# A change to a kernel

A Trainium2 kernel in Tile. Each change is traced through the code before it is run; then its result is given, and at the end why.

## The inputs

From the reference program:

~~~python
D_MODEL = 2048
BATCH = 1
SEQ = 256
DEPTH = 2
GRID_W = 64
CTX_LEN = 256
N_MIXERS = 3
EXPAND = 2
D_BRANCH = EXPAND * D_MODEL
FNET_GROUPS = 16
FNET_GROUP_DIM = D_BRANCH // FNET_GROUPS
ATTN_HEAD_DIM = 64
ATTN_Q_HEADS = D_BRANCH // ATTN_HEAD_DIM
ATTN_KV_HEADS = 8
ATTN_GROUP = ATTN_Q_HEADS // ATTN_KV_HEADS
WINDOW = 128
ATTN_BLOCK = 128
ROPE_BASE = 10000.0
GMLP_CHUNK = 128
GMLP_GROUPS = 16
GMLP_GROUP_DIM = D_BRANCH // GMLP_GROUPS
EPS = 1e-6
NEG_INF = -1e30
kernel_name = 'hybrid_fnet_swa_gmlp_prefix_dit'
_drawn_inputs = setup_inputs
def setup_inputs(seed: int = 0) -> dict:
    key = jax.random.key(seed)
    ks = jax.random.split(key, 18)
    n_of = [len(range(m, DEPTH, N_MIXERS)) for m in range(N_MIXERS)]
    kvw2 = 2 * ATTN_KV_HEADS * ATTN_HEAD_DIM
    def nrm(k, shape, s):
        return jax.random.normal(k, shape, jnp.float32) * s
    return {
        'x': nrm(ks[0], (BATCH, SEQ, D_MODEL), 1.0),
        'c': nrm(ks[1], (BATCH, D_MODEL), 1.0),
        'ctx': nrm(ks[2], (BATCH, CTX_LEN, D_MODEL), 1.0),
        'c_ctx': nrm(ks[3], (D_MODEL,), 1.0),
        'norm_g': 1.0 + nrm(ks[4], (DEPTH, D_MODEL), 0.02),
        'ada_w': nrm(ks[5], (DEPTH, D_MODEL, 3 * D_MODEL), 0.5 * D_MODEL ** -0.5),
        'ada_b': nrm(ks[6], (DEPTH, 3 * D_MODEL), 0.02),
        'w_out': nrm(ks[7], (DEPTH, D_BRANCH, D_MODEL), D_BRANCH ** -0.5),
        'fnet_w_in': nrm(ks[8], (n_of[0], D_MODEL, 2 * D_BRANCH), D_MODEL ** -0.5),
        'fnet_w_mix': nrm(ks[9], (n_of[0], FNET_GROUPS, FNET_GROUP_DIM, FNET_GROUP_DIM), FNET_GROUP_DIM ** -0.5),
        'attn_w_in': nrm(ks[10], (n_of[1], D_MODEL, 2 * D_BRANCH + kvw2), D_MODEL ** -0.5),
        'attn_sink': nrm(ks[11], (n_of[1], ATTN_Q_HEADS), 0.5),
        'gmlp_w_in': nrm(ks[12], (n_of[2], D_MODEL, 3 * D_BRANCH), D_MODEL ** -0.5),
        'gmlp_w_s': nrm(ks[13], (n_of[2], GMLP_GROUPS, GMLP_CHUNK, GMLP_CHUNK), GMLP_CHUNK ** -0.5),
        'gmlp_b_s': 1.0 + nrm(ks[14], (n_of[2], GMLP_GROUPS, GMLP_CHUNK), 0.02),
        'gmlp_ln_g': 1.0 + nrm(ks[15], (n_of[2], D_BRANCH), 0.02),
        'gmlp_ln_b': nrm(ks[16], (n_of[2], D_BRANCH), 0.02),
        'final_g': 1.0 + nrm(ks[17], (D_MODEL,), 0.02),
    }
def setup_inputs(seed=0):
    import zlib
    import numpy as np
    out = dict(_drawn_inputs(seed))
    spreads = {}
    factors = {'ctx': 4.084, 'norm_g': 8.0, 'ada_b': 4.499, 'attn_sink': 8.0, 'final_g': 2.823}
    for name, (base, spread) in spreads.items():
        noise = np.random.default_rng([zlib.crc32(name.encode()), seed]).standard_normal(out[name].shape)
        drawn = base * np.exp(spread * noise) if base else spread * noise
        out[name] = __import__('jax').numpy.asarray(drawn.astype(out[name].dtype))
    for name, factor in factors.items():
        out[name] = (out[name] * factor).astype(out[name].dtype)
    return out
~~~

## The kernel

This version passes the check below. Parts that the changes do not touch are left out, as marked.

~~~python
from contextlib import ExitStack, contextmanager, nullcontext
import numpy as np
import concourse.bass as bass
import concourse.tile as tile
from concourse import bass_isa, mybir
from concourse._compat import with_exitstack
from concourse.masks import make_identity
F32 = mybir.dt.float32
F32R = mybir.dt.float32r
F16 = mybir.dt.float16
BF16 = mybir.dt.bfloat16
AF = mybir.ActivationFunctionType
ALU = mybir.AluOpType
AX = mybir.AxisListType
P = 128
D = 2048
KT = D // P
DB = 4096
NB = DB // P
# ... lines 20 to 26 left out
def tile_dit(ctx: ExitStack, tc: tile.TileContext, a: dict, out: bass.AP):
    nc = tc.nc
    V, S, PE, GP = nc.vector, nc.scalar, nc.tensor, nc.gpsimd
    const = ctx.enter_context(tc.tile_pool(name="const", bufs=1))
    rawp = ctx.enter_context(tc.tile_pool(name="raw", bufs=3))
    wsp = ctx.enter_context(tc.tile_pool(name="ws", bufs=6))
    actp = ctx.enter_context(tc.tile_pool(name="act", bufs=33))
    pp = ctx.enter_context(tc.tile_pool(name="ps", bufs=8, space=bass.MemoryType.PSUM))
    dram = ctx.enter_context(tc.tile_pool(name="dram", bufs=1, space=bass.MemoryType.DRAM))
    def psum():
        return pp.tile([P, 512], F32, tag="ps", name="ps")
    def raw(src, q=None):
        t = rawp.tile([P, D], F32, tag="raw", name="raw")
        n = src.shape[-1]
        last_dma[0] = (q or nc.sync).dma_start(t[:, :n], src).ins
        return t
    last_dma = [None]
    def act(dt=F32, n=512):
        return actp.tile([P, n], dt, tag="act", name="act")
# ... lines 46 to 50 left out
    def split(h, l, src, eng=V):
        last_cast[0] = S.copy(h, src).ins
        last_sub[0] = eng.tensor_tensor(l, src, h.bitcast(F32), op=ALU.subtract).ins
    def half_split(t, i):
        h = wsp.tile([P, 1024], F32R, tag="ws", name="wh")
        l = wsp.tile([P, 1024], F32R, tag="ws", name="wl")
        split(h, l, t[:, i * 1024 : (i + 1) * 1024])
        return h, l
    def ws_split(t):
        return [half_split(t, i) for i in range(2)]
    def mm3(o, wh, wl, xh, xl, start, stop):
        PE.matmul(o, wh, xh, start=start, stop=False)
        PE.matmul(o, wh, xl, start=False, stop=False)
        return PE.matmul(o, wl, xh, start=False, stop=stop).ins
    def rsqrt(pool, src, w, tag, ahead=None, high=None):
# ... lines 66 to 68 left out
        if ahead is None:
            V.tensor_scalar(v, src, 1.0 / D, EPS, op0=ALU.mult, op1=ALU.add)
        else:
            V.tensor_scalar(v, ahead, 1.0 / D, EPS, op0=ALU.mult, op1=ALU.add)
            V.scalar_tensor_tensor(v, src, 1.0 / D, v, op0=ALU.mult, op1=ALU.add).ins
        pow_end[0] = GP.tensor_tensor(r, v, mhalf[:, 0:w], op=ALU.pow).ins
        V.tensor_tensor(t, r, r, op=ALU.mult)
        V.scalar_tensor_tensor(t, t, -0.5, v, op0=ALU.mult, op1=ALU.mult)
        if high is not None:
            V.scalar_tensor_tensor(high, t, 1.5, r, op0=ALU.add, op1=ALU.mult)
        V.scalar_tensor_tensor(r, t, 1.5, r, op0=ALU.add, op1=ALU.mult)
# ... lines 80 to 87 left out
    def bcast_rows(r4, dst):
        o = psum()
# ... lines 90 to 92 left out
    gs0 = const.tile([P, KT, 2], F32, name="gs0")
    sh0 = const.tile([P, KT, 2], F32, name="sh0")
    gt0 = const.tile([P, KT, 2], F32, name="gt0")
    gs1 = const.tile([P, KT, 2], F32, name="gs1")
    sh1 = const.tile([P, KT, 2], F32, name="sh1")
    gt1 = const.tile([P, KT, 1], F32, name="gt1")
    cc = cload("cc", [P, KT, 2], nc.sync)
    adab = cload("adab", [P, 2, 3, KT, 2], nc.scalar)
    ng = cload("ng", [P, 2, KT, 2], nc.scalar)
    S.activation(cc, cc, AF.Silu)
    fold_end = [None]
    def load_uh(g, kh, ld=raw, *until):
        return ld(a["wu"][g, kh], *until)[:, : 8 * 2 * 127].rearrange("p (k s c) -> p k s c", k=8, s=2)
    def fold_uh(v, g, kh):
        m = wsp.tile([P, 8, 127], F32, tag="ws", name="wm")
        fold_end[0] = V.tensor_tensor(m, v[:, :, 0, :], v[:, :, 1, :], op=ALU.subtract).ins
# ... lines 109 to 116 left out
            nc.gpsimd.dma_start(out=v[:, :, 0, :], in_=b, accum_op=ALU.add)
        return v[:, :, 0, :], m
    def split_part(nm, t):
        l = wfp.tile([P, 8, 127], F32R, tag="wf", name=f"w{nm}l")
        h = wfp.tile([P, 8, 127], F32R, tag="wf", name=f"w{nm}h")
        split(h, l, t)
        return h, l
    def split_uh(v, m):
        return {"m": split_part("m", m), "p": split_part("p", v)}
    lay0 = ctx.enter_context(ExitStack())
    adap = lay0.enter_context(tc.tile_pool(name="ada", bufs=1))
    def small(tag, dt=F32, bufs=4):
        return adap.tile([P, 1], dt, tag=tag, name=tag, bufs=bufs)
    def squares(dump, src, col, scale=1.0):
        sq_ins[0] = S.activation(dump, src, AF.Square, scale=scale, accum_out=col).ins
    def total(col):
        tot = small("tot")
        GP.partition_all_reduce(tot, col, P, bass_isa.ReduceOp.add)
        return tot
    def scale(tot, down=None, bufs=6):
        u, d = small("up", bufs=bufs), small("dn", bufs=bufs)
        V.tensor_scalar(u.bitcast(I32), tot.bitcast(I32), -0.5, float(204 << 23), op0=ALU.mult, op1=ALU.add)
        V.reciprocal(d, u)
        if down is not None:
            S.activation(d, d, AF.Copy, scale=down)
        return u, d
    sq_ins = [None]
    def split16(h, l, src, up):
        last_cast[0] = S.activation(h, src, AF.Copy, scale=up).ins
        last_sub[0] = V.scalar_tensor_tensor(l, src, up, h, op0=ALU.mult, op1=ALU.subtract).ins
    def half16():
        return wsp.tile([P, D], F16, tag="ws", name="w16")
    r_bc = adap.tile([P, 512], F32, name="r_bc")
    c32 = adap.tile([P, KT, 32], F32, name="c32")
    GP.memset(c32, 0.0)
    V.tensor_copy(c32[:, :, 0:2], cc)
    hx = []
    us = ctx.enter_context(ExitStack())
    sta = ctx.enter_context(ExitStack())
    std = ctx.enter_context(ExitStack())
    sx = sta.enter_context(tc.tile_pool(name="sx", reuse_waits="tile", bufs=1))
    with tc.tile_pool(name="st", reuse_waits="tile", bufs=1, side="right") as st:
        xn = [sx.tile([P, D], F32, name=f"xn{t}") for t in range(4)]
# ... lines 160 to 163 left out
        f0 = st.tile([P, KT, 2], F32, name="f0")
        sh16 = st.tile([P, KT, 2], F32, name="sh16")
        dump = st.tile([P, D], F32, tag="raw2", name="dump", bufs=2)
        sxd = std.enter_context(tc.tile_pool(name="sxd", reuse_waits="tile", bufs=1, side="right"))
# ... lines 168 to 171 left out
        for t in range(4):
# ... lines 173 to 175 left out
            V.tensor_scalar(dh[:, t], dm[:, t % 2], rr[:, t : t + 1], None, op0=ALU.mult)
            V.scalar_tensor_tensor(dl[:, t], dm[:, t % 2], rr[:, t : t + 1], dh[:, t].bitcast(F32), op0=ALU.mult, op1=ALU.subtract)
        ring = [["raw", -1] for _ in range(3)] + [["raw2", -1], ["raw2", 0]] + [["raw3", -1] for _ in range(2)]
        def raw_st(src, until, slots=7, kind=None):
            slot = min([r for r in ring[:slots] if kind in (None, r[0])], key=lambda r: r[1])
            slot[1] = until
            if slot[0] == "raw":
                return raw(src)
            t = (st if slot[0] == "raw2" else sxd).tile([P, D], F32, tag=slot[0], name=slot[0], bufs=2)
            nc.sync.dma_start(t[:, : src.shape[-1]], src)
# ... lines 186 to 188 left out
        def pe_next():
            with tc.issue_after(pe_end[0]) if pe_end[0] else nullcontext():
# ... lines 191 to 194 left out
        def ada_tile(i):
            nb, which, kg = i // 8, 1 - i // 4 % 2, i % 4
            t = raw_st(a["awp"][which, nb, kg], i / 2)
            if kg == 0:
                oa[0] = psum()
            for j in range(4):
                with pe_next():
                    r = PE.matmul(oa[0][j * 32 : (j + 1) * 32, :], c32[:, kg * 4 + j, :], t[:, j * 512 : (j + 1) * 512], start=kg == 0, stop=kg == 3)
            pe_end[0] = r.ins
        def ada_rows():
            rows = st.tile([P, 512], F32, tag="rows", name="rows")
            rows_end[0] = S.copy(rows, oa[0]).ins
            return rows
        def ada_fin(nb, which, rows):
            o2 = psum()
# ... lines 210 to 212 left out
            pe_end[0] = r.ins
            kq = slice(nb * 4, nb * 4 + 4)
            dst = (sh0, gs0)[which][:, kq, :]
            V.tensor_reduce(dst, o2.rearrange("p (a j s) -> p a s j", a=4, j=4)[:, :, 0:2, :], axis=AX.X, op=ALU.add)
            V.tensor_tensor(dst, dst, adab[:, 0, which, kq], op=ALU.add)
            if which:
                V.scalar_tensor_tensor(dst, dst, 1.0, ng[:, 0, kq], op0=ALU.add, op1=ALU.mult)
        def fix_f0(nb):
            kq = slice(nb * 4, nb * 4 + 4)
            V.tensor_scalar(sh16[:, kq], sh0[:, kq], 16.0, None, op0=ALU.mult)
            V.tensor_tensor(f0[:, kq], f0[:, kq], gs0[:, kq], op=ALU.mult)
            V.tensor_tensor(f0[:, kq], f0[:, kq], sh16[:, kq], op=ALU.add)
            for k in range(nb * 4, nb * 4 + 4):
                h, l = hx[k]
                V.tensor_copy(h[:, :, 0], f0[:, k, :])
                f0_end[0] = V.tensor_tensor(l[:, :, 0], f0[:, k, :], h[:, :, 0].bitcast(F32), op=ALU.subtract).ins
        xs, od = {}, {}
        def x_split(nb, ss_=(0, 1)):
            for s in ss_:
                hl = [wsp.tile([P, 1024], F32R, tag="ws", name=n_) for n_ in ("xh", "xl")]
                for t in range(2):
                    h, l = (w[:, t * 512 : (t + 1) * 512] for w in hl)
                    x = xn[s * 2 + t][:, nb * 512 : (nb + 1) * 512]
                    if nb:
                        split(h, l, x)
# ... lines 238 to 241 left out
        def dft_unit(k, ss_=(0, 1)):
            nb, j = k // 4, k % 4
            if k not in od:
                od[k] = psum()
            q = slice(j * P, (j + 1) * P)
# ... lines 247 to 271 left out
        def u_step(g, nm, k):
# ... lines 273 to 281 left out
            wh, wl = wu[g][k // 8][nm]
# ... lines 283 to 291 left out
        for g, nm, k in (
            (0, "m", 0), (0, "p", 0), (0, "m", 4), (1, "m", 0), (0, "p", 4), (1, "p", 0), (1, "m", 4), (0, "s", 0), (1, "p", 4), (0, "s", 4),
            (0, "m", 8), (1, "m", 8), (0, "p", 8), (1, "p", 8), (0, "s", 8), (2, "m", 0), (2, "m", 4), (0, "m", 12), (1, "m", 12),
            (2, "m", 8), (2, "m", 12), (2, "p", 0), (2, "p", 4), (2, "p", 8), (0, "p", 12), (0, "s", 12), (1, "p", 12), (2, "p", 12),
        ):
            fill += [(g, nm, k + i) for i in range(4)]
        def fill_pe(n):
            for _ in range(n):
                g, nm, k = fill.pop(0)
# ... lines 301 to 355 left out
        wfp = us.enter_context(tc.tile_pool(name="wfp", reuse_waits="tile", bufs=8))
# ... lines 357 to 367 left out
        ua = us.enter_context(tc.tile_pool(name="ua", reuse_waits="tile", bufs=2))
# ... lines 369 to 398 left out
        mk = cload("mk", [96, G], nc.scalar, adap)
        wsr = wsp.tile([P, 512], F32, tag="ws", name="wsr")
        nc.scalar.dma_start(wsr, a["wsp"])
        ada_fin(*pend.pop())
        fix_f0(1)
        with tc.issue_after(rows_end[0]), tc.issue_after(f0_end[0]):
# ... lines 405 to 408 left out
        with tc.issue_after(last_sub[0]):
# ... lines 410 to 412 left out
        split(ch, cl, cst)
        spw = wsp.tile([P, 1024], F32R, tag="ws", name="spw")
        sph, spl = spw[:, 0:512], spw[:, 512:1024]
        split(sph, spl, wsr)
# ... lines 417 to 426 left out
        with pe_next(), tc.issue_after(f0_end[0]):
# ... lines 428 to 430 left out
        with tc.issue_after(scale_end[0]):
# ... lines 432 to 436 left out
        with tc.issue_after(scale_act[0]):
# ... lines 438 to 445 left out
        with tc.issue_after(f0_end[0]):
            wu[1][1]["p"] = split_part("p", raws[1, 1][0])
        def split_ws(nm, t):
            l = wsp.tile([P, 8, 127], F32R, tag="ws", name=f"w{nm}l")
            h = wsp.tile([P, 8, 127], F32R, tag="ws", name=f"w{nm}h")
            split(h, l, t)
            return h, l
        def fold_2(kh, nm):
            v = v2[kh]
            if nm == "p":
# ... lines 456 to 458 left out
            fold_end[0] = V.tensor_tensor(m, v[:, :, 0, :], v[:, :, 1, :], op=ALU.subtract).ins
# ... lines 460 to 467 left out
        with tc.issue_after(f0_end[0]):
            m2 = fold_2(0, "m")
        ada_tile(27)
        v2.append(load_uh(2, 1, raw_st, 20, 5, "raw2"))
        rows = ada_rows()
        with tc.issue_after(rows_end[0]):
            wu[2][0]["m"] = split_ws("m", m2)
        fill_pe(2)
        with tc.issue_after(fold_end[0]):
            ada_fin(3, 1, rows)
        for k in range(12, KT):
            with tc.issue_after(last_sub[0]):
# ... lines 480 to 483 left out
        with tc.issue_after(scale_end[0]):
            m2 = fold_2(1, "m")
        with tc.issue_after(fold_end[0]):
            fold_2(0, "p")
        wu[2][1]["m"] = split_ws("m", m2)
        with tc.issue_after(last_sub[0]):
            fold_2(1, "p")
        fill_pe(6)
        ada_tile(30)
        fill_pe(4)
        ada_tile(31)
        rows = ada_rows()
        for kh in range(2):
            wu[2][kh]["p"] = split_part("p", v2[kh][:, :, 0, :])
        fill_pe(4)
        ada_fin(3, 0, rows)
        fix_f0(3)
        fill_pe(len(fill))
    w4 = adap.tile([P, 4], F32, name="w4")
    hsc = adap.tile([P, 2, KT, 2], F32, name="hsc")
    hq = [small("hq") for _ in range(3)]
    squares(hsc[:, 0], gs0, hq[0], 64.0)
    squares(hsc[:, 1], sh0, hq[1], 1.5)
    V.tensor_tensor(hq[2], hq[0], hq[1], op=ALU.add)
    hup, hdn = scale(total(hq[2]))
    V.tensor_scalar(hsc[:, 0], gs0, hup, None, op0=ALU.mult)
    V.tensor_scalar(hsc[:, 1], sh0, hup, None, op0=ALU.mult)
    fd = [dram.tile([P, 512], F32, name=f"fd{b}") for b in range(NB)]
    up = us.enter_context(tc.tile_pool(name="up", reuse_waits="tile", bufs=2))
    ft_end = [None] * 3
    evacs = []
    @contextmanager
    def after_evac(g):
        with tc.issue_after(evacs[g][0]), tc.issue_after(evacs[g][1]):
            yield
    asp = up.tile([96, 2, 130], F32R, name="asp", bufs=1)
    for g in range(G):
        if g == 2:
            mix0 = ft_end[0]
        if g == 3:
            with tc.issue_after(f0_end[0]):
                f3 = [fold_uh(load_uh(g, kh), g, kh) for kh in range(2)]
            w = [split_uh(*f3[0]), {"m": split_part("m", f3[1][1])}]
            with tc.issue_after(ft_end[0]), tc.issue_after(ft_end[2]):
                w[1]["p"] = split_part("p", f3[1][0])
            mix1 = ft_end[0]
        elif g == 4:
            w = []
            for kh in range(2):
                with tc.issue_after((mix0, mix1)[kh]):
                    v, m = fold_uh(load_uh(g, kh), g, kh)
                    w.append({"m": split_part("m", m)})
                    if kh == 0:
                        w[0]["p"] = split_part("p", v)
        elif g > 4:
            with tc.issue_after(evacs[g - 2][1]):
                f3 = [fold_uh(load_uh(g, kh), g, kh) for kh in range(2)]
            w = [{"m": split_part("m", f3[0][1])}]
            v = f3[1][0]
        else:
            w = wu[g]
        if g == 0:
            am = []
            for i in range(2):
                mh = up.tile([P, 2, P], F32R, name=f"mh{i}", bufs=1)
                ml = up.tile([P, 2, P], F32R, name=f"ml{i}", bufs=1)
                for z in (mh, ml):
                    S.activation(z[:, :, 0], ident[:, 0:2], AF.Copy, scale=0.0)
                am.append((mh, ml))
        if g == 1:
            pqh, pql, sp = m1
        elif g > 2:
            pqh, pql, sp = load_m(g)
        if g == 13:
            w1 = small("w1", bufs=1)
            V.tensor_reduce(w1, w4, axis=AX.X, op=ALU.add)
            u4, d4 = scale(total(w1), hdn)
        if 8 <= g < 12:
            t = raw(a["wz0"][g - 8])
            squares(t, t, w4[:, g - 8 : g - 7])
        if g > 4:
            with tc.issue_after(m_end[2]):
                w.append({"m": split_part("m", f3[1][1])})
                w[0]["p"] = split_part("p", f3[0][0])
        if g > 3:
            with after_evac(g - 1), tc.issue_after(m_end[0]), tc.issue_after(m_end[1]):
                w[1]["p"] = split_part("p", v)
        oa = {} if g > 2 else ou[g]
        def part(xs, ks=range(KT)):
            for nm, c0, c1 in xs:
                if nm not in oa:
                    oa[nm] = psum()[0:127, 0 : 2 * (c1 - c0)].rearrange("p (s j) -> p s j", s=2)
            for k in ks:
                for nm, c0, c1 in xs:
                    wh, wl = w[k // 8][nm]
                    h, l = hx[k]
                    r = mm3(oa[nm], wh[:, k % 8, :], wl[:, k % 8, :], h[:, :, c0:c1], l[:, :, c0:c1], k == 0, k == KT - 1)
            return r
        if g == 2:
            with tc.issue_after(f0_end[0]), tc.issue_after(pe_end[0]):
# ... lines 584 to 586 left out
        elif g == G - 1:
            part(parts, range(2))
            mix()
            part(parts, range(2, KT))
        if g == 0:
            ov = ou[0]["s"]
            S.copy(asp[0:32], ov)
            asp_end = [S.copy(asp[64:96], ov).ins]
            pqh, pql, sp = m0
            asp_end.append(V.tensor_tensor(asp[32:64], ov, asp[0:32].bitcast(F32), op=ALU.subtract).ins)
        mh, ml = am[g % 2]
        split(mh[0:127, :, 1:128], ml[0:127, :, 1:128], oa["m"][:, :, 1:128])
# ... lines 599 to 602 left out
        ph = up.tile([127, 2, 130], F32R, tag="aph", name="aph")
        pl = up.tile([127, 2, 130], F32R, tag="apl", name="apl")
        split(ph, pl, oa["p"])
        evacs.append((last_cast[0], last_sub[0]))
        def mix(g=g, mh=mh, ml=ml, ph=ph, pl=pl, pqh=pqh, pql=pql, sp=sp):
            for db in range(2):
                q = slice(db * P, (db + 1) * P)
                q2 = slice(GD + db * P, GD + (db + 1) * P)
                gs_ = psum()
                gv = gs_[:, 0:256].rearrange("p (s j) -> p s j", s=2)
                mm3(gv, pqh[0:127, q2], pql[0:127, q2], mh[0:127], ml[0:127], True, True)
                gc = psum()
                gcv = gc[:, 0:260].rearrange("p (s j) -> p s j", s=2)
                PE.matmul(gcv, sp[:, q], asp, start=True, stop=False)
                mm3(gcv, pqh[0:127, q], pql[0:127, q], ph, pl, False, True)
                gsb = up.tile([P, 2, P], F32, tag="gsb", name="gsb")
                S.copy(gsb, gv)
                ft = up.tile([P, 2, N], F32, tag="ft", name="ft")
                V.tensor_tensor(ft[:, :, 0:128], gcv[:, :, 0:128], gsb, op=ALU.subtract)
                ft_end[0] = V.tensor_tensor(ft[:, :, 129:256], gcv[:, :, 1:128], gsb[:, :, 1:128], op=ALU.add).ins
                if g == G - 3:
                    ft_end[1] = ft_end[0]
                ft_end[2] = S.copy(ft[:, :, 128:129], gcv[:, :, 128:129]).ins
                (nc.gpsimd if 0 < g < G - 2 else nc.scalar).dma_start(fd[g * 2 + db], ft.rearrange("p s j -> p (s j)"))
# ... lines 627 to 629 left out
    def ada_done(i):
        layer, which, dst = ((0, 2, gt0), (1, 1, gs1), (1, 0, sh1), (1, 2, gt1))[i]
# ... lines 632 to 634 left out
        if (layer, which) == (1, 1):
            V.scalar_tensor_tensor(dst, dst, 1.0, ng[:, 1], op0=ALU.add, op1=ALU.mult)
    def ada_jobs():
        for pieces in ((0,), (1, 2, 3)):
            for kh in range(2):
                cb = adap.tile([P, 2, 1024], F32, tag="cb", name="cb")
                with tc.issue_after(hs_end[2]):
                    nc.gpsimd.dma_start(cb, a["crow"][:, kh].broadcast_to([P, 2, 1024]))
                with tc.issue_after(hs_end[1]):
                    S.activation(cb, cb, AF.Silu)
                for i in pieces:
                    for fg in range(8):
                        w = ada_raw(a["adw"][i, kh, fg])
                        for f in range(2):
                            wf = w[:, f * 1024 : f * 1024 + 1024]
                            for s in range(2 if i < 3 else 1):
                                V.tensor_tensor_reduce(junk, wf, cb[:, s], 1.0, 0.0, ALU.mult, ALU.add, acc[:, i, kh, fg * 2 + f, s : s + 1])
                        if kh == 1 and fg == 7:
                            ada_done(i)
                        yield
        while True:
            yield
    ada = ada_jobs()
# ... lines 658 to 670 stand in the diff
            hl = act(F16, 1024)
            for s in range(2):
                q = slice(s * N, (s + 1) * N)
                t, h, l = xt[:, q], hl[:, q], hl[:, 512 + s * N : 512 + (s + 1) * N]
                with tc.issue_after(ft_end[1]):
                    V.scalar_tensor_tensor(t, t, hsc[:, 0, k, s : s + 1], r_bc[:, q], op0=ALU.mult, op1=ALU.mult)
# ... lines 677 to 800 stand in the diff
        o = psum()
        for j in range(4):
            PE.transpose(o[:, j * P : (j + 1) * P], x1[c * 4 + j][:, tb * P : (tb + 1) * P], ident)
# ... lines 804 to 812 stand in the diff
    r4h = const.tile([P, 4], F32R, name="r4h")
    r4l = const.tile([P, 4], F32R, name="r4l")
    r4 = rsqrt(const, ssum[1], 4, "q", ssum[0], r4h)
    V.tensor_tensor(r4l, r4, r4h.bitcast(F32), op=ALU.subtract)
    r_bc1 = act()
    with tc.issue_after(st_end[0]):
        o = psum()
        PE.transpose(o[0:KT, 0:P], gt1.rearrange("p k s -> p (k s)"), ident)
        gr = const.tile([KT, P], F32, name="gr")
        S.copy(gr, o[0:KT, 0:P])
        with tc.issue_after(pow_end[0]):
            nc.gpsimd.dma_start(gated.rearrange("o (k p) -> (o k) p", p=P), gr)
        for c, tb in ((0, 0), (0, 1), (1, 0), (1, 1), (2, 0)):
            x1_turn(tb, c)
    r_ps = [psum()[:, 0:N] for _ in range(2)]
    for t in range(4):
        for i, rp in enumerate((r4h, r4l)):
            bc_end = PE.matmul(r_ps[t // 2][:, t % 2 * P : (t % 2 + 1) * P], rp[:, t : t + 1].broadcast_to([P, P]), identr, start=i == 0 and t % 2 == 0, stop=i == 1 and t % 2 == 1).ins
    with tc.issue_after(bc_end):
        x1_turn(1, 2)
    lay0.close()
    l1c = ctx.enter_context(tc.tile_pool(name="l1c", reuse_waits="tile", bufs=1))
# ... lines 835 to 838 left out
    V.tensor_scalar(nsink, sink, -1.0, None, op0=ALU.mult)
    V.tensor_scalar(sink, sink, -float(np.log(PS)), None, op0=ALU.add)
    def roped(dst, src, tb, pool, tag="rt", eng=V):
        t2 = pool.tile([P, 512], F32, tag=tag, name="rt")
        sv = src.rearrange("p (h d) -> p h d", d=64)
        eng.tensor_tensor(dst.rearrange("p (h d) -> p h d", d=64), sv, rope[:, 0, tb, :].unsqueeze(1).broadcast_to([P, 8, 64]), op=ALU.mult)
        s4 = src.rearrange("p (h a t i) -> p h a t i", a=2, t=2, i=16)
        t4 = t2.rearrange("p (h a t i) -> p h a t i", a=2, t=2, i=16)
        sn = rope[:, 1, tb, :].rearrange("p (a t i) -> p a t i", a=2, t=2)
        for t in range(2):
            eng.tensor_tensor(t4[:, :, :, t, :], s4[:, :, :, 1 - t, :], sn[:, :, t, :].unsqueeze(1).broadcast_to([P, 8, 2, 16]), op=ALU.mult)
        eng.tensor_tensor(dst, dst, t2, op=ALU.add)
    with tc.tile_pool(name="h1", reuse_waits="tile", bufs=16) as h1p:
# ... lines 852 to 854 left out
        with tc.tile_pool(name="kvp", reuse_waits="tile", bufs=2) as kvp:
            hc1 = []
            oner = kvp.tile([P, P], F32R, name="oner", bufs=1)
            S.activation(oner, ident, AF.Identity, bias=1.0, scale=0.0)
            for k in range(KT):
# ... lines 860 to 862 left out
                for s, h in ((0, hx), (1, hc)):
                    q = slice(s * N, (s + 1) * N)
                    V.scalar_tensor_tensor(t[:, q], x1[k][:, q], gs1[:, k, s : s + 1], r_bc1[:, q] if k else r_ps[s], op0=ALU.mult, op1=ALU.mult)
                    a_ = S.activation(h[:, 0:N], t[:, q], AF.Identity, bias=sh1[:, k, s : s + 1]).ins
                    if s == 0:
                        a_end = a_
                    e = V.scalar_tensor_tensor(h[:, N : 2 * N], t[:, q], sh1[:, k, s : s + 1], h[:, 0:N].bitcast(F32), op0=ALU.add, op1=ALU.subtract).ins
                if k == 0:
                    h_end = [e] + [S.copy(r_bc1[:, i * N : (i + 1) * N], r_ps[i]) for i in range(2)]
                    with tc.issue_after(bc_end), tc.issue_after(a_end):
                        x1_turn(0, 3)
                        x1_turn(1, 3)
                hx1.append(hx)
                hc1.append(hc)
            o = [[psum() for _ in range(2)] for _ in range(4)]
            for kg in range(8):
                with tc.issue_after(h_end[0]), tc.issue_after(sq_end[0]):
                    w = ws_split(raw(a["wkv"][kg])) if kg else [w0, half_split(wr, 1)]
                for j in range(2):
                    k = kg * 2 + j
                    wh, wl = w[j]
                    for tb in range(4):
                        h = (hx1, hc1)[tb // 2][k]
                        c = (tb % 2) * P
                        for kv in range(2):
                            q = slice(kv * 512, (kv + 1) * 512)
                            mm3(o[tb][kv], h[:, c : c + P], h[:, N + c : N + c + P], wh[:, q], wl[:, q], k == 0, k == KT - 1)
            kr = []
            for tb in range(4):
# ... lines 892 to 894 left out
                vs.append((t, ab))
# ... lines 896 to 900 left out
                kr.append(t)
            l1 = psum()
            for tb in range(4):
                PE.matmul(l1, oner, vs[tb][1], start=tb == 0, stop=tb == 3)
            l1s, up_, ex = act(), act(), act(I32)
            V.tensor_scalar(l1s, l1, 2.0**-96, None, op0=ALU.max)
            V.tensor_scalar(ex, l1s.bitcast(I32), 23, None, op0=ALU.logical_shift_right)
            V.tensor_scalar(up_.bitcast(I32), ex, -1.0, 268.0, op0=ALU.mult, op1=ALU.add)
            V.tensor_scalar(up_.bitcast(I32), up_.bitcast(I32), 23, None, op0=ALU.logical_shift_left)
            V.tensor_scalar(ex, ex, -30.0, None, op0=ALU.add)
            dn = [actp.tile([P, 4, 2, 64], F32, tag="act", name="dn") for _ in range(2)]
            for i in range(2):
                V.tensor_scalar(dn[i].bitcast(I32), ex[:, i * N : (i + 1) * N].rearrange("p (h d) -> p h d", d=64).unsqueeze(2).broadcast_to([P, 4, 2, 64]), 23, None, op0=ALU.logical_shift_left)
            for tb in range(4):
                t = vs[tb][0]
                va = actp.tile([P, 8, P], F16, tag="act", name="v")
                tv = t.rearrange("p (h d) -> p h d", d=64)
                V.tensor_tensor(t, t, up_, op=ALU.mult)
                S.copy(va[:, :, 0:64], tv)
                GP.tensor_tensor(va[:, :, 64:128], tv, va[:, :, 0:64], op=ALU.subtract)
                v01.append(va)
# ... lines 922 to 924 left out
        with tc.tile_pool(name="at", reuse_waits="tile", bufs=2) as at:
# ... lines 926 to 933 left out
            def y_split(k):
                if 16 <= k < 24:
                    t = act(F32R)
                else:
                    t = (h1p if k < 16 else fin[0]).tile([P, 512], F32R, tag="h1" if k < 16 else "ys", name="ys", bufs=16)
                split(t[:, 0:N], t[:, N : 2 * N], y1[k // 2][:, (k % 2) * N : (k % 2 + 1) * N], GP if k < 24 else V)
                yh.append(t)
# ... lines 941 to 959 left out
            def prep_kk(hk):
# ... lines 961 to 963 left out
                src = kT[hk // 2][b : b + 64, :]
# ... lines 965 to 1018 left out
            def prep(u):
                kind, n, i, _ = u
                if kind == "o":
                    return w1_next()
                src = (kind, n, i // 2)
# ... lines 1024 to 1026 left out
            ready = {}
            def emit_unit():
# ... lines 1029 to 1044 left out
                wh, wl = w
# ... lines 1046 to 1176 left out
        with tc.tile_pool(name="fin", reuse_waits="tile", bufs=1) as fp:
# ... lines 1178 to 1206 left out
            for kg in range(16):
                w = ws_split(raw(a["wo1b"][kg]))
                for j in range(2):
                    k = kg * 2 + j
                    wh, wl = w[j]
# ... lines 1212 to 1221 left out
            def finish(tb):
                s2, v, t2, r = (fp.tile([P, 1], F32, tag=n_, name=n_, bufs=2) for n_ in ("s2", "fv", "ft", "fr"))
# ... lines 1224 to 1227 left out
                last = ss[:, tb * 4 + n : tb * 4 + n + 1]
# ... lines 1229 to 1233 left out
                wide = rawp.tile([P, D], F32, tag="raw", name="wide")
                for c, c0, c1 in ((2, 0, 256), (0, 0, 512), (2, 256, 512), (3, 0, 512), (1, 0, 512)):
                    t = x2[tb][c][:, c0:c1]
                    q = slice(c * 512 + c0, c * 512 + c1)
                    if c == 3:
                        V.scalar_tensor_tensor(wide[:, q], t, r, fg[:, q], op0=ALU.mult, op1=ALU.mult)
                        q = slice(1280, D)
                        t = wide[:, q]
                    elif c == 2:
                        o_ = wide[:, q] if c0 else t
                        V.tensor_scalar(o_, t, r, None, op0=ALU.mult)
                        if c0:
                            continue
                    else:
                        S.activation(t, t, AF.Copy, scale=r)
                    (nc.scalar if tb and c == 1 else nc.sync).dma_start(out[tb * P : (tb + 1) * P, q], t)
            held = []
            for kg in range(8):
                t = raw(a["wo1c"][kg])
                if kg < 5:
                    w = [(h[:, q], l[:, q]) for h, l in ws_split(t) for q in (slice(0, 512), slice(512, 1024))]
                else:
                    w = []
                    for i in range(2):
                        if kg * 2 + i < 13:
                            for j in range(2):
                                h, l = act(F32R), act(F32R)
                                split(h, l, t[:, (i * 2 + j) * 512 : (i * 2 + j + 1) * 512])
                                w.append((h, l))
                        else:
                            h, l = half_split(t, i)
                            w += [(h[:, q], l[:, q]) for q in (slice(0, 512), slice(512, 1024))]
                for j in range(4):
                    step(kg * 4 + j, 0, *w[j])
                    if kg < 5:
                        step(kg * 4 + j, 1, *w[j])
                    else:
                        held.append((kg * 4 + j, w[j]))
            evac(0, 3, o[0])
            finish(0)
            for k, w in held[:-4]:
                step(k, 1, *w, last=NB - 5)
            evac(1, 3, o[1], square=False)
            for h in range(2):
                q = slice(h * 256, h * 256 + 256)
                o[1] = psum()
                for k, w in held[-4:]:
                    step(k, 1, *w, q, NB - 4)
# ... lines 1282 to 1286 left out
def _tables():
# ... lines 1288 to 1292 left out
    t = {"dmat": dm.reshape(2, P, N).transpose(1, 0, 2)}
# ... lines 1294 to 1307 left out
    cs = np.stack([np.cos(an), np.cos(an)], 2).reshape(N, 64)
    sn = np.stack([-np.sin(an), np.sin(an)], 2).reshape(N, 64)
    t["rope"] = np.stack([cs, sn]).reshape(2, 2, P, 64).transpose(2, 0, 1, 3)
# ... lines 1311 to 1317 left out
def _layout(i):
    ac = np.ascontiguousarray
# ... lines 1320 to 1324 left out
    m["xT"] = ac(xp.T.reshape(KT, P, 512).transpose(1, 0, 2))
    feat = lambda v: v.reshape(v.shape[:-1] + (-1, P))
    m["cc"] = ac(np.stack([i["c"][0].reshape(KT, P), i["c_ctx"].reshape(KT, P)], -1).transpose(1, 0, 2))
    b = i["ada_b"].reshape(2, 3, KT, P).transpose(3, 0, 1, 2)
    m["adab"] = ac(np.stack([b, b], -1))
    g = i["norm_g"].reshape(2, KT, P).transpose(2, 0, 1)
    m["ng"] = ac(np.stack([g, g], -1))
    w = i["ada_w"][0][:, :4096].reshape(4, 4, P, 2, 4, 512)
    m["awp"] = ac(w.transpose(3, 4, 0, 2, 1, 5).reshape(2, 4, 4, P, D))
    wf = i["fnet_w_in"][0]
    u = wf[:, :DB].reshape(2, 8, P, G, GD)
    ab = np.stack([u[..., 1:128], u[..., 255:128:-1]], -2)
    m["wu"] = ac(ab.transpose(3, 0, 2, 1, 4, 5).reshape(G, 2, P, 8 * 2 * 127))
    sp = np.concatenate([wf[:, :DB].reshape(KT, P, G, GD)[..., 0], wf[:, :DB].reshape(KT, P, G, GD)[..., 128]], -1)
    m["wsp"] = ac(sp.transpose(1, 0, 2).reshape(P, KT * 32))
    wm = i["fnet_w_mix"][0]
    wa = np.concatenate([wm[:, 1:128], wm[:, 0:1]], 1)
    wb = np.concatenate([wm[:, 255:128:-1], wm[:, 128:129]], 1)
    m["wm"] = ac(np.stack([wa, wb], 2))
# ... lines 1344 to 1350 stand in the diff
    wa = i["attn_w_in"][0]
    m["wkv"] = ac(wa[:, DB : DB + 1024].reshape(8, 2, P, 1024).transpose(0, 2, 1, 3).reshape(8, P, D))
    m["wq"] = ac(wa[:, :DB].reshape(4, 4, P, 8, 512).transpose(3, 0, 2, 1, 4).reshape(8, 4, P, D))
    m["wz1"] = ac(wa[:, DB + 1024 :].reshape(KT, P, NB, P).transpose(2, 1, 0, 3).reshape(NB, P, D))
    w1 = i["w_out"][1]
    for nm, c0, kn, cn in (("wo1a", 0, 4, 512), ("wo1b", 512, 2, 1024), ("wo1c", 1536, 4, 512)):
        m[nm] = ac(w1[:, c0 : c0 + cn].reshape(NB // kn, kn, P, cn).transpose(0, 2, 1, 3).reshape(NB // kn, P, D))
    m["sink"] = ac(np.broadcast_to(i["attn_sink"][0], (P, 64)))
    m["fg"] = ac(i["final_g"].reshape(1, D))
    return m
_OUT = (N, D)
def kernel(**inputs):
    import concourse.bacc as bacc
    from concourse.bass_utils import run_bass_kernel_spmd
    inputs = {k: np.asarray(v) for k, v in inputs.items()}
    arrays = _layout(inputs)
# ... lines 1367 to 1373 left out
~~~

## The check

Each version is built for the chip and then run in the instruction-level simulator with its race detector on. The run must end, and the outputs must be finite and agree with the reference within bounds. A version can fail by a data race, a semaphore race, a deadlock, NaN or inf, wrong values, a read of memory that it has not written, or a refusal by the build. The simulator fills memory that was never written with NaN and refuses most reads of bytes that still belong to an earlier tile. Tile gives a tile its slot at its first write; tiles of one tag take their slots in the order in which the code first writes them, while other ready work may be reordered; a deadlock over slots is found when the kernel is built.

## Change 1, to the kernel above

~~~diff
--- before.py
+++ after.py
@@ -658,13 +658,20 @@
     adat = lay0.enter_context(tc.tile_pool(name="adat", bufs=1))
     junk = adat.tile([P, 1024], BF16, name="junk")
     acc = adat.tile([P, 4, 2, KT, 2], F32, name="acc")
-    with tc.tile_pool(name="yp", reuse_waits="tile", bufs=32) as ypool:
-        ys = []
-        for b in range(NB):
-            y = ypool.tile([P, 512], F32, tag="y", name="y")
-            ys.append(y)
+    YA = 8
+    with tc.tile_pool(name="yp", reuse_waits="tile", bufs=33 - YA) as ypool, tc.tile_pool(name="zp", reuse_waits="tile", bufs=3) as zp:
+        ys = [act() if b < YA else ypool.tile([P, 512], F32, tag="y", name="y") for b in range(NB)]
         hs = []
         hs_end = [None] * 3
+        turn = [0]
+        def raw6(src):
+            turn[0] += 1
+            if turn[0] % 2:
+                return raw(src)
+            t = zp.tile([P, D], F32, tag="rawz", name="rawz")
+            last_dma[0] = nc.sync.dma_start(t, src).ins
+            return t
+        ada_raw = raw6
         def make_hs(k):
             xt = act()
             hs_end[2] = nc.gpsimd.dma_start(xt, a["xT"][:, k, :]).ins
@@ -677,124 +684,131 @@
                 hs_end[1] = S.activation(h, t, AF.Identity, bias=hsc[:, 1, k, s : s + 1]).ins
                 hs_end[0] = V.scalar_tensor_tensor(l, t, hsc[:, 1, k, s : s + 1], h, op0=ALU.add, op1=ALU.subtract).ins
             hs.append((hl[:, 0:512], hl[:, 512:1024]))
-        with tc.tile_pool(name="zp", reuse_waits="tile", bufs=1) as zp:
-            turn = [0]
-            def raw4(src):
-                turn[0] += 1
-                if turn[0] % 4:
-                    return raw(src)
-                t = zp.tile([P, D], F32, tag="rawz", name="rawz")
-                last_dma[0] = nc.sync.dma_start(t, src).ins
-                return t
-            ada_raw = raw4
-            def z_out(b, o, dn):
-                y = ys[b]
-                z = act()
-                S.activation(z, o, AF.Silu, scale=dn)
-                V.tensor_tensor(y, y, z, op=ALU.mult)
-                if b >= 4:
-                    with tc.issue_after(hs_end[0]) if b < 8 else nullcontext():
-                        for _ in range(2 if b in (10, 17, 24) else 1):
-                            next(ada)
-            def fetch(b):
-                t, h, q = raw4(a["wz"][b - 4]), half16(), small("wq")
-                squares(h, t, q)
-                return t, h, *scale(total(q), hdn)
-            o4 = [psum() for _ in range(4)]
-            for kg in range(4):
-                wr = raw4(a["wz0"][kg])
-                wh, wl = half16(), half16()
-                for i in range(2):
-                    make_hs(kg * 4 + i * 2)
-                    q = slice(i * 1024, (i + 1) * 1024)
-                    with tc.issue_after(hs_end[0]) if kg else nullcontext(), tc.issue_after(hs_end[1]) if kg else nullcontext():
-                        split16(wh[:, q], wl[:, q], wr[:, q], u4)
-                    make_hs(kg * 4 + i * 2 + 1)
-                for j in range(4):
-                    k = kg * 4 + j
-                    for b in range(4):
-                        q = slice(j * 512 + b * P, j * 512 + (b + 1) * P)
-                        mm3(o4[b], wh[:, q], wl[:, q], hs[k][0], hs[k][1], k == 0, k == KT - 1)
-            for b in range(4):
-                with tc.issue_after(last_dma[0]):
-                    nc.sync.dma_start(ys[b], fd[b])
-            for b in range(4):
-                z_out(b, o4[b], d4)
-            nxt = {4: fetch(4), 5: fetch(5)}
-            for b in range(4, NB):
-                t, wh, wu_, wd = nxt.pop(b)
-                wl = half16()
-                split16(wh, wl, t, wu_)
-                if b + 2 < NB:
-                    nxt[b + 2] = fetch(b + 2)
-                with tc.issue_after(last_dma[0]):
-                    nc.sync.dma_start(ys[b], fd[b])
-                o = psum()
-                for k in range(KT):
-                    q = slice(k * P, (k + 1) * P)
-                    mm3(o, wh[:, q], wl[:, q], hs[k][0], hs[k][1], k == 0, k == KT - 1)
-                z_out(b, o, wd)
-        ada_raw = raw
-        x1, sqs = [], []
-        yy = {}
-        def y_split0(i):
-            for j in range(2):
-                h, l = act(F32R), act(F32R)
-                split(h, l, ys[i % 16 * 2 + j])
-                yy[i, j] = (h, l)
-        def evac0(k, o):
-            t = xin.pop(0)
-            t2 = act()
+        yq = adap.tile([P, NB], F32, name="yq")
+        yup, ydn, yy = [None] * 2, [None] * 2, []
+        def z_out(b, o, dn):
+            y = ys[b]
+            z = act()
+            S.activation(z, o, AF.Silu, scale=dn)
+            V.tensor_tensor(y, y, z, op=ALU.mult)
+            squares(z, y, yq[:, b : b + 1])
+        def y_scale(i):
+            q = small("yt", bufs=2)
+            V.tensor_reduce(q, yq[:, i * 16 : i * 16 + 16], axis=AX.X, op=ALU.add)
+            yup[i], ydn[i] = scale(total(q))
+        def y_split():
+            b = len(yy)
+            t = act(F16, 1024) if 16 <= b < 16 + YA else ypool.tile([P, 1024], F16, tag="y", name="y16")
+            split16(t[:, 0:512], t[:, 512:1024], ys[b], yup[b // 16])
+            yy.append((t[:, 0:512], t[:, 512:1024]))
+        def ada_step(n):
+            for _ in range(n):
+                next(ada)
+        outs = [(b, 0) for b in range(4)] + [(b, 1) for b in range(4)] + [(b, i) for b in range(4, KT) for i in range(2)]
+        jobs = [("wz", b - 4, b) for b in range(4, NB)] + [("wo0", (b, i), i) for b, i in outs]
+        ready = {}
+        def fetch(n):
+            if n >= len(jobs):
+                return
+            nm, at_, i = jobs[n]
+            t, h, q = raw6(a[nm][at_]), half16(), small("wq")
+            squares(h, t, q)
+            ready[n] = t, h, *scale(total(q), hdn if nm == "wz" else ydn[i])
+        def weights(n):
+            t, wh, up_, dn = ready.pop(n)
+            wl = half16()
+            split16(wh, wl, t, up_)
+            fetch(n + 2)
+            return wh, wl, dn
+        o4 = [psum() for _ in range(4)]
+        for kg in range(4):
+            wr = raw6(a["wz0"][kg])
+            wh, wl = half16(), half16()
+            for i in range(2):
+                make_hs(kg * 4 + i * 2)
+                q = slice(i * 1024, (i + 1) * 1024)
+                with tc.issue_after(hs_end[0]) if kg else nullcontext(), tc.issue_after(hs_end[1]) if kg else nullcontext():
+                    split16(wh[:, q], wl[:, q], wr[:, q], u4)
+                make_hs(kg * 4 + i * 2 + 1)
+            for j in range(4):
+                k = kg * 4 + j
+                for b in range(4):
+                    q = slice(j * 512 + b * P, j * 512 + (b + 1) * P)
+                    mm3(o4[b], wh[:, q], wl[:, q], hs[k][0], hs[k][1], k == 0, k == KT - 1)
+        for b in range(4):
+            with tc.issue_after(last_dma[0]):
+                nc.sync.dma_start(ys[b], fd[b])
+        for b in range(4):
+            z_out(b, o4[b], d4)
+        fetch(0)
+        fetch(1)
+        for b in range(4, NB):
+            wh, wl, dn = weights(b - 4)
+            with tc.issue_after(last_dma[0]):
+                nc.sync.dma_start(ys[b], fd[b])
+            o = psum()
+            for k in range(KT):
+                q = slice(k * P, (k + 1) * P)
+                mm3(o, wh[:, q], wl[:, q], hs[k][0], hs[k][1], k == 0, k == KT - 1)
+            z_out(b, o, dn)
+            if b == 15:
+                y_scale(0)
+            if b >= 16:
+                y_split()
+            with tc.issue_after(hs_end[0]) if b < 8 else nullcontext():
+                ada_step(1)
+        x1, sqs, xin = [], [], {}
+        sq_end, st_end, sums = [None], [None], []
+        def evac0(b, i, o, dn):
+            t = xin[b]
+            gd = adap.tile([P, 2], F32, tag="gd", name="gd", bufs=4)
+            V.tensor_scalar(gd, gt0[:, b, :], dn, None, op0=ALU.mult)
+            t2 = act() if i else None
             for s in range(2):
                 q = slice(s * N, (s + 1) * N)
-                V.scalar_tensor_tensor(t[:, q], o[:, q], gt0[:, k, s : s + 1], t[:, q], op0=ALU.mult, op1=ALU.add)
-                if k >= 14:
+                V.scalar_tensor_tensor(t[:, q], o[:, q], gd[:, s : s + 1], t[:, q], op0=ALU.mult, op1=ALU.add)
+                if i and b >= 14:
                     sq_end[0] = S.activation(t2[:, q], t[:, q], AF.Square).ins
+            if i == 0:
+                return
             x1.append(t)
-            if k < 14:
+            if b < 14:
                 S.activation(t2, t, AF.Square)
-            if 0 < k < 13:
+            if 0 < b < 13:
                 V.tensor_tensor(sqs[0], sqs[0], t2, op=ALU.add)
             else:
                 sqs.append(t2)
         def row_sums(i):
             for t in range(4):
                 st_end[0] = PE.matmul(sums[i // 2][:, (i % 2 * 4 + t) * 64 : (i % 2 * 4 + t + 1) * 64], sqs[i][:, t * P : (t + 1) * P], ones.broadcast_to([P, 64]), start=True, stop=True).ins
-        xin, sq_end, st_end, sums = [], [None], [None], []
         identr = act(F32R)[:, 0:P]
         S.copy(identr, ident)
-        ada_rate = {2: 2, 4: 2, 6: 2, 14: 0, 15: 0, 16: 0, 25: 2, 26: 2, 27: 2, 28: 2, 29: 0, 30: 0, 31: 0}
-        y_split0(0)
-        for i in range(32):
-            sw, kg = i // 16, i % 16
-            if kg == 0:
-                o = [psum() for _ in range(8)]
-            w = ws_split(raw(a["wo0"][sw, kg]))
-            if i < 31:
-                y_split0(i + 1)
-            else:
+        for n, (b, i) in enumerate(outs):
+            if n == 0:
+                y_scale(1)
+            wh, wl, dn = weights(n + NB - 4)
+            if n < 4:
+                for _ in range(4):
+                    y_split()
+            if i == 0:
+                t = act()
+                nc.gpsimd.dma_start(t, a["xT"][:, b, :])
+                xin[b] = t
+            if n == 31:
                 wr = raw(a["wkv"][0])
                 w0 = half_split(wr, 0)
-            if kg >= 12:
-                for k in range(sw * 8 + (kg - 12) * 2, sw * 8 + (kg - 12) * 2 + 2):
-                    t = act()
-                    nc.gpsimd.dma_start(t, a["xT"][:, k, :])
-                    xin.append(t)
-            for _ in range(ada_rate.get(i, 1)):
-                next(ada)
-            edge = kg in (0, 15)
-            for j, b in [(j, b) for b in range(8) for j in range(2)] if edge else [(j, b) for j in range(2) for b in range(8)]:
-                q = slice(b * P, (b + 1) * P)
-                last = i == 31 and (j, b) == (1, 7)
-                if last:
-                    sums.append(psum())
+            ada_step(0 if n > 29 else 2 if n > 19 else 1)
+            o = psum()
+            for k in range(16):
+                q = slice(k * P, (k + 1) * P)
+                if n == 31 and k == 15:
+                    sums += [psum(), psum()]
                     with tc.issue_after(e):
-                        row_sums(0)
-                        row_sums(1)
-                with tc.issue_after(st_end[0]) if last else nullcontext():
-                    e = mm3(o[b], w[j][0][:, q], w[j][1][:, q], *yy[i, j], kg + j == 0, kg * 2 + j == NB - 1)
-                if kg == 15 and j == 1:
-                    evac0(sw * 8 + b, o[b])
+                        for j in range(3):
+                            row_sums(j)
+                with tc.issue_after(st_end[0]) if st_end[0] else nullcontext():
+                    e = mm3(o, wh[:, q], wl[:, q], *yy[i * 16 + k], k == 0, k == 15)
+            evac0(b, i, o, dn)
     x1d = dram.tile([2, P, D], F32, name="x1d")
     gated = dram.tile([1, D], F32, name="gated")
     def x1_turn(tb, c):
@@ -804,9 +818,7 @@
         t = act()
         S.copy(t, o)
         nc.sync.dma_start(x1d[tb, :, c * 512 : (c + 1) * 512], t)
-    sums.append(psum())
-    for i in (2, 3):
-        row_sums(i)
+    row_sums(3)
     ssum = [const.tile([P, 4], F32, name=f"ssum{i}") for i in range(2)]
     for d, b in zip(ssum, sums):
         V.tensor_reduce(d, b.rearrange("p (i t c) -> p t i c", i=2, t=4)[:, :, :, 0], axis=AX.X, op=ALU.add)
@@ -1344,7 +1356,7 @@
     m["wz0"] = ac(wf[:, DB : DB + 512].reshape(4, 4, P, 512).transpose(0, 2, 1, 3).reshape(4, P, D))
     m["wz"] = ac(wf[:, DB + 512 :].reshape(KT, P, NB - 4, P).transpose(2, 1, 0, 3).reshape(NB - 4, P, D))
     wo = i["w_out"][0]
-    m["wo0"] = ac(wo.reshape(16, 2, P, 2, 1024).transpose(3, 0, 2, 1, 4).reshape(2, 16, P, D))
+    m["wo0"] = ac(wo.reshape(2, 16, P, KT, P).transpose(3, 0, 2, 1, 4).reshape(KT, 2, P, D))
     ad = [i["ada_w"][0][:, 2 * D :]] + [i["ada_w"][1][:, j * D : (j + 1) * D] for j in (1, 0, 2)]
     m["adw"] = ac(np.stack(ad).reshape(4, 2, 1024, 8, 2, P).transpose(0, 1, 3, 5, 4, 2).reshape(4, 2, 8, P, D))
     m["crow"] = ac(np.stack([i["c"][0], i["c_ctx"]]).reshape(2, 2, 1024).transpose(1, 0, 2)[None])
~~~

### Trace

**Step 1. The hunks in order.**
- Hunk 1: `YA = 8`. The `yp` pool goes from 32 to `33 - YA` slots of 2 KiB, and `zp` from 1 to 3 slots of 8 KiB. The first eight `ys` go to tag "act" and the rest to tag "y". `raw6` alternates `raw` and `rawz`, and `ada_raw` keeps that name.
- Hunk 2a: `yq` [P, 32]; `z_out` adds a `squares`; `y_scale` and `y_split` make fp16 high and low halves of y in tags "act" and "y".
- Hunk 2b: a single job list serves `wz` and `wo0`, with prefetch by two.
- Hunk 2c: the output loop becomes 32 passes of (b, i), one PSUM tile each; `evac0` runs per pass with `gd`; `sums` and `row_sums` move.
- Hunk 3: `row_sums(3)` alone stays after the loop.
- Hunk 4: `wo0` is laid out as (KT, 2, P, D).

**Step 2. Space.** `yp` plus `zp` went from 32 x 2 + 8 = 72 KiB to 25 x 2 + 24 = 74 KiB. `yq`, `gd` and `yt` add a few hundred bytes in `adap`. Growth is about 2.3 KiB. Tiles in left-out lines take part, so a total cannot be formed here.

**Step 3. Do the weights in `wo0` match their use?** The reshape (2, 16, P, KT, P), transposed (3, 0, 2, 1, 4), gives [b][i][partition][k][column], so `a["wo0"][b, i]` is [P, 2048] with columns k*128 onwards for k-tile i*16 + k. The loop slices `wh[:, q]` at k*P and pairs it with `yy[i * 16 + k]`. Each pass sums 16 k-tiles, and passes i = 0 and i = 1 each add into `t`, which starts as xT. That agrees with the product.

**Step 4. Are the scales written before their reads?** Job 28 is (wo0, (0, 0), 0), fetched from `weights(26)` at b = 30; it reads `ydn[0]`, set by `y_scale(0)` at b = 15. Job 32 is the first with i = 1, fetched in `weights(30)` at n = 2; `y_scale(1)` ran at n = 0. `yup[0]` serves splits 0 to 15, from b = 16 on, and `yup[1]` serves 16 to 31, from n = 0 on. No scale is read as None. Long-lived tiles of tag "dn" are `hdn`, `ydn[0]` and `ydn[1]`; three weights in flight make six, the `bufs=6` of `scale`.

**Step 5. Row sums.** `sqs` gains entries at b = 0, 13, 14 and 15, all at i = 1. At n = 31, k = 15, entries 0 to 2 exist, and `row_sums(2)` uses `sums[1]`, which the two `psum()` calls supplied. `row_sums(3)` follows `evac0(15, 1)`. Each matmul there has `start=True` on its own 64 columns and nothing accumulates over them later; the Trainium skill's PSUM page says the flag clears bits and not data, so earlier columns of the bank survive.

**Step 6. Slots of tag "y", first trips.** The pool has 33 - 8 = 25 slots. `ys[8]` to `ys[31]` live there, each first written by `nc.sync.dma_start(ys[b], fd[b])` in pass b. The split tiles come from

`t = act(F16, 1024) if 16 <= b < 16 + YA else ypool.tile([P, 1024], F16, tag="y", name="y16")`

where b is `len(yy)`. Splits 0 to 15 therefore take tag "y". One split is made per pass from 16 on (`if b >= 16: y_split()`).
- Pass 15 ends with `ys[8..15]`: 8 slots held.
- Pass 16 writes `ys[16]` (9 held), then split 0 takes one (10). It reads `ys[0]`, an "act" tile, so its end frees a slot in "act" and none in "y".
- Pass 17: 11, then 12. Each pass up to 23 adds two.
- Pass 23: `ys[8..23]` is 16 and splits 0 to 7 are 8, so 24 held.

**Step 7. Pass 24.** `ys[24]` is loaded: 17 + 8 = 25, the pool is full. Split 8 then calls `split16(t[:, 0:512], ...)` into a new "y" tile from `ys[8]`. Which of the 25 slots can come free before that write?
- `ys[8]` is the source of this same split, so it is released only after both halves are written.
- `ys[9..24]` are read by splits 9 to 24, which come later; splits 9 to 15 are also "y" tiles and must be first written after split 8.
- Splits 0 to 7 are read by `*yy[i * 16 + k]` in the output passes. These passes need `yy[0..15]`, and pass n = 0 accumulates over all sixteen, split 8 among them.

No slot can be freed, so the first write of split 8 waits for a release that itself follows split 8.

**Step 8. Could another order avoid it?** Holding back the load of `ys[24]` would leave a slot, but tiles of one tag are first written in code order and the load of `ys[24]` stands before split 8. Even with that one deferred, the demand keeps growing: before split 15 at pass 31 the live set is `ys[15..31]` (17) plus splits 0 to 14 (15), 32 tiles, and split 15 is the thirty-third. The pool size `33 - YA` equals that count with eight tiles taken away, but the "act" choice covers splits 16 to 23 and not the eight that are live at that peak. The shortage is eight slots, not a borderline one.

**Step 9. Does the "act" tag block earlier?** It holds `ys[0..7]` and 16 `hs` pairs, 24 of 33, with `xt` and `z` passing through. Older holders would be in left-out lines; the printed code leaves nine slots for transients. From pass 16 the "act" `ys` are freed one at a time, so nothing stops there before pass 24.

**Step 10. Remaining places.** The load of `ys[b]` follows the `fd` stores through Tile's dependency tracking on the DRAM tile. `squares(z, y, ...)` overwrites `z` after the multiply that reads it, which is a tracked write after read. `V.scalar_tensor_tensor(t, o, gd, t)` takes one tensor from PSUM, which the PSUM page allows. `xin[b]` stays live across i = 0 and 1; four of these are open in the first eight passes.

**Step 11. Weighing.** The slot cycle at split 8 of tag "y" depends on no timing: 25 slots, 25 live tiles, and every release behind the waiting write. It is met when the kernel is scheduled at build. The 2.3 KiB growth is only a possible refusal. The forecast is a deadlock over slots of the `yp` pool.

Verdict before the run: it deadlocks (chance of passing: 4 in 100).

### Result

The version deadlocked.

~~~text
DeadlockException: Deadlock detected!
Tile y16_6174 (needed by I-6175, InstActivation from kernel.py::145) is waiting for a slot of tag 'y' of pool 'yp' (bufs=25); all of that tag's slots are held by y16_5545, y16_5623, y16_5701, y16_5779, y16_5859, y16_5940, y16_6018, y16_6096, y_4121, y_4122, y_4123, y_4124, y_4125, y_4126, y_4127, y_4128, y_4129, y_4130, y_4131, y_4132, y_4133, y_4134, y_4135, y_4136, y_4137.
Tile raw_7006 (needed by I-7007, InstDMACopy from kernel.py::41) is waiting for a slot of tag 'raw' (without tag= or offset=, a tile's tag is its name) of pool 'raw' (bufs=3); all of that tag's slots are held by raw_6742, raw_6830, raw_6918.
Tile rawz_8556 (needed by I-8557, InstDMACopy from kernel.py::672) is waiting for a slot of tag 'rawz' (without tag= or offset=, a tile's tag is its name) of pool 'zp' (bufs=3); all of that tag's slots are held by rawz_8391, rawz_8409, rawz_8488.
If the tiles on a line above must be live at the same time, raise bufs= for their tag or give some of them another tag.
  line 1382, in kernel: with tile.TileContext(nc, schedule_with_timeline_sim=True) as tc:
~~~

## Trying a fix

Steps 7 and 8 find this: `y16_6174` is split 8, and tag 'y' with bufs=25 is held by eight y16 tiles (splits 0 to 7) and seventeen y tiles (`ys[8..24]`). The repair puts splits 0 to 7, which replace the "act" `ys[0..7]`, in tag "act".

~~~diff
--- before.py
+++ after.py
@@ -699,5 +699,5 @@
         def y_split():
             b = len(yy)
-            t = act(F16, 1024) if 16 <= b < 16 + YA else ypool.tile([P, 1024], F16, tag="y", name="y16")
+            t = act(F16, 1024) if b < YA else ypool.tile([P, 1024], F16, tag="y", name="y16")
             split16(t[:, 0:512], t[:, 512:1024], ys[b], yup[b // 16])
             yy.append((t[:, 0:512], t[:, 512:1024]))
~~~

At pass 31, tag "y" holds `ys[15..31]` and splits 8 to 14, 24 tiles, so split 15 takes the twenty-fifth slot. Each later split needs one slot and frees one. Tag "act" holds 16 `hs` tiles, eight y tiles and a few transients, under 33, if no left-out holder remains; near n = 29 about 28 are live. Pool sizes do not change. Numeric faults hidden by the deadlock remain the main risk. Chance of passing: 77 in 100.

The patched version passed the check.

The run confirms `b < YA`: with 25 "y" slots the build no longer deadlocks, the space total fits, and the values agree with the reference in the simulator; the patched version was not run on a chip. The patch cures the fault with no added `issue_after` and gives up only the "act" place of splits 16 to 23, which now take "y". The forecast's "about 28 are live" rested on the printed lines, and left-out lines may add holders; the pass fixes no exact count.

## Why change 1 failed

The rule that decides comes from the stated check: a first write waits until a slot of its tag is released, and tiles of one tag are first written in code order. Splits 0 to 7 are read only by output passes that need split 8 too, so their slots cannot come free before it. The other seventeen slots hold `ys[8..24]`, which split 8 itself and later splits read. Before the change, tag "y" held only the 32 `ys` in 32 slots, and the splits took "act".

On a chip. The build stops while the instructions are being ordered, so no program exists and nothing reaches a chip.

The trace in hindsight. Steps 6 to 8 decided it, and their counts recount correctly. Step 4 is wrong at "three weights in flight make six": `hdn` is last read in the fetch of job 27, at b = 29, before `y_scale(1)` writes `ydn[1]`, so the printed loops show at most five "dn" tiles live. The step also left out `d4`, which lives until `z_out` of b = 3, before three weights are in flight. Steps 2 and 9 rested on left-out lines for the space total and older "act" holders; the pass of the patched version, with its pool sizes unchanged, settles both for that version.

To carry over. When a change puts two kinds of tile under one tag, count both together at the pass where their sum is greatest, and check that the tiles sent to another tag are among those live at that peak.
